# A change to a kernel

A Trainium2 kernel in raw Bass. Each change is traced through the code before it is run; then its result is given, and at the end why.

## The inputs

From the reference program:

~~~python
D_MODEL = 1024
BATCH = 1
SEQ = 256
DEPTH = 2
N_MIXERS = 2
N_DIFF = (DEPTH + 1) // 2
N_RET = DEPTH // 2
DA_HEADS = 8
DA_HEAD_DIM = 64
DA_V_DIM = 2 * DA_HEAD_DIM
Q_BLOCK = 128
RET_HEADS = 4
RET_DK = 256
RET_DV = 512
RET_CHUNK = 128
N_EXPERTS = 64
TOP_K = 8
N_GROUPS = 8
TOPK_GROUPS = 4
EXPERT_FF = 256
SHARED_FF = 256
ROUTED_SCALE = 2.5
DISPATCH_BLOCK = 128
EPS = 1e-6
kernel_name = "hybrid_diffattn_retnet_moe_adaln"
_drawn_inputs = setup_inputs
def setup_inputs(seed: int = 0) -> dict:
    key = jax.random.key(seed)
    ks = jax.random.split(key, 25)
    D, F, SF, E = D_MODEL, EXPERT_FF, SHARED_FF, N_EXPERTS
    nrm = lambda k, shape, s: jax.random.normal(k, shape, jnp.float32) * s
    gain = lambda k, shape: 1.0 + 0.02 * jax.random.normal(k, shape, jnp.float32)
    ret_in = 2 * RET_HEADS * RET_DK + 2 * RET_HEADS * RET_DV
    return {
        "x": nrm(ks[0], (BATCH, SEQ, D), 1.0),
        "c": nrm(ks[1], (BATCH, D), 1.0),
        "norm_mix": gain(ks[2], (DEPTH, D)),
        "norm_ffn": gain(ks[3], (DEPTH, D)),
        "ada_w": nrm(ks[4], (DEPTH, D, 6 * D), 0.5 * D ** -0.5),
        "ada_b": nrm(ks[5], (DEPTH, 6 * D), 0.02),
        "da_w_in": nrm(ks[6], (N_DIFF, D, 6 * DA_HEADS * DA_HEAD_DIM), D ** -0.5),
        "da_w_out": nrm(ks[7], (N_DIFF, DA_HEADS * DA_V_DIM, D), (DA_HEADS * DA_V_DIM) ** -0.5),
        "da_lq1": nrm(ks[8], (N_DIFF, DA_HEAD_DIM), 0.1),
        "da_lk1": nrm(ks[9], (N_DIFF, DA_HEAD_DIM), 0.1),
        "da_lq2": nrm(ks[10], (N_DIFF, DA_HEAD_DIM), 0.1),
        "da_lk2": nrm(ks[11], (N_DIFF, DA_HEAD_DIM), 0.1),
        "da_subln": gain(ks[12], (N_DIFF, DA_V_DIM)),
        "ret_w_in": nrm(ks[13], (N_RET, D, ret_in), D ** -0.5),
        "ret_w_out": nrm(ks[14], (N_RET, RET_HEADS * RET_DV, D), (RET_HEADS * RET_DV) ** -0.5),
        "ret_gn": gain(ks[15], (N_RET, RET_HEADS * RET_DV)),
        "router_w": nrm(ks[16], (DEPTH, D, E), D ** -0.5),
        "router_b": nrm(ks[17], (DEPTH, E), 0.01),
        "exp_w1": nrm(ks[18], (DEPTH, E, D, F), D ** -0.5),
        "exp_w3": nrm(ks[19], (DEPTH, E, D, F), D ** -0.5),
        "exp_w2": nrm(ks[20], (DEPTH, E, F, D), F ** -0.5),
        "sh_w1": nrm(ks[21], (DEPTH, D, SF), D ** -0.5),
        "sh_w3": nrm(ks[22], (DEPTH, D, SF), D ** -0.5),
        "sh_w2": nrm(ks[23], (DEPTH, SF, D), SF ** -0.5),
        "final_norm": gain(ks[24], (D,)),
    }
def setup_inputs(seed=0):
    import zlib
    import numpy as np
    out = dict(_drawn_inputs(seed))
    spreads = {}
    factors = {'da_lk1': 4.382, 'da_lq2': 4.776, 'ret_gn': 6.727, 'final_norm': 2.847}
    for name, (base, spread) in spreads.items():
        noise = np.random.default_rng([zlib.crc32(name.encode()), seed]).standard_normal(out[name].shape)
        drawn = base * np.exp(spread * noise) if base else spread * noise
        out[name] = __import__('jax').numpy.asarray(drawn.astype(out[name].dtype))
    for name, factor in factors.items():
        out[name] = (out[name] * factor).astype(out[name].dtype)
    return out
~~~

## The kernel

This version passes the check below. Parts that the changes do not touch are left out, as marked.

~~~python
import math
from contextlib import ExitStack
import concourse.bass as bass
from concourse import mybir
F32 = mybir.dt.float32
BF16 = mybir.dt.bfloat16
F32R = mybir.dt.float32r
I32 = mybir.dt.int32
ALU = mybir.AluOpType
ACT = mybir.ActivationFunctionType
AX_X = mybir.AxisListType.X
P = 128
EPS = 1e-6
# ... lines 14 to 18 left out
GROUPS, TOPG, TOPK = 8, 4, 8
# ... lines 20 to 40 stand in the diff
    return order, moe
def trunk(nc, x, c, norm_mix, norm_ffn, ada_w, ada_b, da_w_in, da_w_out, da_lq1, da_lk1, da_lq2, da_lk2,
          da_subln, ret_w_in, ret_w_out, ret_gn, router_w, router_b, exp_w1, exp_w3, exp_w2,
          sh_w1, sh_w3, sh_w2, final_norm, out):
    _, T, D = x.shape
    TC, KD = T // P, D // P
# ... lines 47 to 54 left out
    order, MOE0 = plan_stream()
# ... lines 56 to 58 left out
    with ExitStack() as ctx:
        def sb(name, shape, dt=F32):
            return ctx.enter_context(nc.sbuf_tensor(name, shape, dt))
# ... lines 62 to 65 left out
        def sem(name):
            return ctx.enter_context(nc.semaphore(name))
        ring, ring_r = zip(*(sb2(f"ring{i}", 2 * TW) for i in range(RING // 2)))
        X = sb("X", [P, TC, D])
# ... lines 70 to 72 left out
        mods, mods_r = sb2("mods", 6 * D)
        gains = mods[:, :].rearrange("p (s d) -> p s d", s=6)
        hT_full = mods[:, 0:2 * D].rearrange("p (k t) -> p k t", k=KD)
        hT_lo = mods_r[:, 0:2 * D].rearrange("p (k t) -> p k t", k=KD)
        arena, arena_r = sb2("arena", 12288)
# ... lines 78 to 88 left out
        before = sb("before", [P, GROUPS, GROUPS])
# ... lines 90 to 92 left out
        cb = sb("cb", [P, KD, 32])
# ... lines 94 to 98 left out
        gn = sb("gn", [P, 16])
        rw = sb("rw", [P, KD, DEPTH * E])
        rb = sb("rb", [P, DEPTH, E])
        soft = sb("soft", [P, 3, 2 * DA_HEADS, 2])
        decay = sb("decay", [P, RET_HEADS, T])
# ... lines 104 to 109 stand in the diff
        brow0 = arena[:, 6912:7424].rearrange("p (s n) -> p s n", s=2)
        nrow0 = arena[:, 7424:7680].rearrange("p (s n) -> p s n", s=1)
# ... lines 112 to 117 stand in the diff
        lprod = arena[:, 11520:11648].rearrange("p (i n) -> p i n", i=2)
# ... lines 119 to 132 left out
        high = {("mix_in", 0): (mods_r[:, 3 * D:5 * D], HH_r[:, 0:2 * D]),
# ... lines 134 to 137 left out
                ("shared", 1): (arena_r[:, 10240:12288], arena_r[:, 3072:5120])}
        first_high = (mods_r[:, 3 * D:5 * D], HH_r[:, 0:2 * D], arena_r[:, 10240:12288])
        def high_of(key):
            kind, l, i = key
            return first_high[i] if (kind, l) == ("mix_in", 1) and i < 3 else high[kind, l][i % 2]
# ... lines 143 to 149 stand in the diff
        S = arena_r[:, 5120:5376]
# ... lines 151 to 193 left out
        third = [HH[:, 0:TW], HH[:, TW:2 * TW], mods[:, 0:TW], mods[:, TW:2 * TW], arena[:, 10240:10240 + TW], arena[:, 6784:6784 + TW]]
        third_w13 = [HH[:, :], mods[:, 0:2 * TW]]
        landed = [sem(f"landed{i}") for i in range(RING)]
        third_in = [sem(f"third_in{t}") for t in range(6)]
# ... lines 198 to 203 stand in the diff
        ada_done, bank_rows_read, rows_ready, row0_ready = (
            sem(n) for n in ("ada_done", "bank_rows_read", "rows_ready", "row0_ready"))
        mod_T_in = [sem(f"mod_T_in{n}") for n in range(4)]
        w_hi, w_lo, rw_rounded, rw_split, oT_full, oT_hi, oT_split = (
# ... lines 208 to 215 stand in the diff
        o_meansq, o_root, o_normed, o_turned, oT_unused = (
            sem(n) for n in ("o_meansq", "o_root", "o_normed", "o_turned", "oT_ready"))
        o_sumsq = sem("o_sumsq")
        lam_sums, lam_exp = sem("lam_sums"), sem("lam_exp")
        decay_arg, decay_exp, decay_ready = sem("decay_arg"), sem("decay_exp"), sem("decay_ready")
        out_done, first_rows_out, x_new = sem("out_done"), sem("first_rows_out"), sem("x_new")
        part_hi, rest_ready, part_mid, parts_ready = (sem(n) for n in ("part_hi", "rest_ready", "part_mid", "parts_ready"))
        scoresT_ready, weights_ready = sem("scoresT_ready"), sem("weights_ready")
        logits_done, scores_ready, chosen_ready, ranks_done, route_ready = (
            sem(n) for n in ("logits_done", "scores_ready", "chosen_ready", "ranks_done", "route_ready"))
        at_rank_ready, experts_placed, limits_ready = (sem(n) for n in ("at_rank_ready", "experts_placed", "limits_ready"))
        sh_up, sh_silu, sh_ready, sh_down = (sem(n) for n in ("sh_up", "sh_silu", "sh_ready", "sh_down"))
        U = [{n: sem(f"{n}{l}") for n in (
# ... lines 229 to 232 left out
        routed_done = sem("routed_done")
# ... lines 234 to 257 left out
            eng.wait_ge(landed[n % RING], 16 * loads[n])
# ... lines 259 to 271 stand in the diff
            hi, lo = high_of(key), slot_r(where[key])
            if key[0] == "mix_out":
# ... lines 274 to 346 left out
        def _(pool):
            steps = [0]
            def step(ins):
                ins.then_inc(pool_step, 1)
                steps[0] += 1
                pool.wait_ge(pool_step, steps[0])
# ... lines 353 to 397 left out
                                         pattern=[[1, GROUPS], [-1, GROUPS]], channel_multiplier=0))
# ... lines 399 to 405 stand in the diff
            def spread(l, s, done):
                pool.dma_start(gains[:, s, :], mod_dram[l, s:s + 1, :].broadcast_to([P, D])).then_inc(done, 16)
            def turn_mods(l, first):
                pool.dma_start(mod_T[:, l, first:first + 2, :],
                               mod_dram[l, first:first + 2].rearrange("s (p k) -> p s k", k=KD)
                               ).then_inc(mod_T_in[2 * l + first // 3], 16)
# ... lines 412 to 414 left out
            for q in range(4):
                pool.dma_start(browB[32 * q:32 * q + 1, :, :],
                               ada_b[1:2].rearrange("a (s q n) -> q a s n", s=6, q=4)[q]).then_inc(rowsB_in, 16)
                for i, g in enumerate((norm_mix, norm_ffn)):
                    pool.dma_start(nrowB[32 * q:32 * q + 1, i, :], g[1:2, 256 * q:256 * (q + 1)]).then_inc(rowsB_in, 16)
# ... lines 420 to 422 left out
            for q in range(4):
                pool.dma_start(browA[32 * q:32 * q + 1, :, :],
                               ada_b[0:1].rearrange("a (s q n) -> q a s n", s=6, q=4)[q, :, 2:5]).then_inc(rowsA_in, 16)
                pool.dma_start(row5[32 * q:32 * q + 1, 0, :], ada_b[0:1, 5 * D + 256 * q:5 * D + 256 * (q + 1)]).then_inc(rowsA_in, 16)
                pool.dma_start(nrowA[32 * q:32 * q + 1, 0, :], norm_ffn[0:1, 256 * q:256 * (q + 1)]).then_inc(rowsA_in, 16)
# ... lines 428 to 434 left out
                pool.dma_start(rb[:, l, :], router_b[l:l + 1, :].broadcast_to([P, E])).then_inc(late_consts_in, 16)
# ... lines 436 to 452 stand in the diff
                nc.gpsimd.iota(limits[:, :, 1, :], pattern=[[0, STEPS], [SLOTS // 2, 7]], base=SLOTS // 2, channel_multiplier=0,
                               allow_small_or_imprecise_dtypes=True).then_inc(limits_ready, 1)
                if l == 1:
                    pool.wait_ge(x_new, 6)
                    pool.dma_start(gains[:, 4, :], final_norm.rearrange("(a d) -> a d", a=1).broadcast_to([P, D])
                                   ).then_inc(last_gain, 16)
# ... lines 459 to 461 left out
                with pool.Fori(0, STEPS) as it:
                    for kind in range(2):
# ... lines 464 to 466 left out
                        with pool.Fori(0, n) as i:
# ... lines 468 to 479 left out
                            for j in range(2):
                                for tc in range(TC):
# ... lines 482 to 485 left out
                                    else:
                                        ins = nc.gpsimd.tensor_scalar(
                                            Pg[:, tc, :].rearrange("p (b j s) -> p j b s", b=2, j=2)[:, j],
                                            slot_no[:, 0:SLOTS // 2].unsqueeze(1).to_broadcast([P, 2, SLOTS // 2]),
# ... lines 490 to 499 stand in the diff
            act.dma_start(X[:, :, :], x[0].rearrange("(c p) d -> p c d", p=P)).then_inc(x_in, 16)
            act.wait_ge(c_in, 16)
            nc.scalar.activation(cs[:, :], cT[:, :], ACT.Silu).then_inc(c_silu, 1)
            def release(k):
                act.sem_inc(tiles_used, k)
            norms = [0]
            def load_root_table():
                nc.scalar.activation(lexp[:, 0:1], ident[:, 0:1], ACT.Sqrt)
            def norm_stats():
                n = norms[0]
                if n in (2, 4):
                    load_root_table()
                for tc in range(TC):
                    if n == 0:
                        act.wait_ge(x_in, 16)
                    else:
# ... lines 516 to 523 stand in the diff
                by_act, by_dve = ((0, 2, 3), (1,)) if n == 0 else ((0, 2), (1, 3))
                def evict(m):
                    act.wait_ge(h_turned, 4 * n + m + 1)
                    for kk in range(2):
                        k = 2 * m + kk
                        ins = nc.scalar.activation(hT_full[:, k, :], banks[m][:, T * kk:T * kk + T], ACT.Identity,
                                                   scale=mod_T[:, n // 2, 3 * (n % 2) + 1, k:k + 1],
                                                   bias=mod_T[:, n // 2, 3 * (n % 2), k:k + 1])
                    ins.then_inc(hT_act, 1)
                def round_high(m):
                    if m in by_act:
                        act.wait_ge(hT_act, (2 * n + 1 if n else 0) + by_act.index(m) + 1)
                    else:
                        act.wait_ge(hT_dve, (2 * n - 1 if n else 0) + by_dve.index(m) + 1)
                    nc.scalar.copy(hT_hi[:, 2 * m:2 * m + 2, :], hT_full[:, 2 * m:2 * m + 2, :]).then_inc(hT_rounded, 1)
# ... lines 539 to 547 left out
            def round_w(*key):
                if key in split:
                    arrived(act, where[key])
                    nc.scalar.copy(high_of(key), slot(where[key])).then_inc(w_hi, 1)
            norm_stats()
            for hd in range(RET_HEADS):
                log_g = math.log1p(-(2.0 ** (-5.0 - hd)))
                act.wait_ge(decay_arg, hd + 1)
                nc.scalar.activation(decay[:, hd, :], decay[:, hd, :], ACT.Exp, scale=log_g).then_inc(decay_exp, 1)
            for s in range(2):
                act.wait_ge(ada_done, s + 1)
# ... lines 559 to 570 left out
            def mixer_out(l, i):
                act.wait_ge(out_done, (0 if l == 0 else 4) + i + 1)
                release(1)
# ... lines 574 to 590 stand in the diff
# ... lines 591 to 607 left out
                with act.Fori(0, STEPS) as it:
                    for kind in range(2):
                        n = act.value_load(npass[0:1, bass.ds(it * 2 + kind, 1)], min_val=1, max_val=(4, 8)[kind])
                        F = (256, P)[kind]
                        with act.Fori(0, n):
                            g = act.snap(unit, min_val=0, max_val=254)
                            act.wait_ge(u["gathered"], g * 2 + 1)
                            for k in range(4):
# ... lines 616 to 619 left out
                                ins = nc.scalar.activation(to, got, ACT.Identity,
                                                           scale=mod_T[:, l, 4, k:k + 1], bias=mod_T[:, l, 3, k:k + 1])
# ... lines 622 to 637 left out
            def square_o(n):
                act.wait_ge(o_ready, n + 1)
                if n >= 2:
                    act.wait_ge(o_sumsq, n - 1)
                nc.scalar.activation(da_junk[:, n % 2, :], da_o[:, n % 2, n // 2, :], ACT.Square,
                                     accum_out=ss[:, DA_HEADS * (n % 2) + n // 2:DA_HEADS * (n % 2) + n // 2 + 1]
                                     ).then_inc(o_sumsq, 1)
# ... lines 645 to 649 left out
            def evict_proj0(i):
                part = i // 3
# ... lines 652 to 655 left out
            def exps(n):
                W = P * (1 + n % 2)
                act.wait_ge(s_ready, n + 1)
                for m in range(2):
                    nc.scalar.activation(da_s[:, n % 2, m, 0:W], da_s[:, n % 2, m, 0:W], ACT.Exp, scale=0.125,
                                         bias=soft[:, 0, n, m:m + 1], accum_out=soft[:, 1, n, m:m + 1]).then_inc(exp_done, 1)
            def release_ada(k):
                act.wait_ge(ada_done, 2 + k + 1)
                release(4)
# ... lines 665 to 668 left out
            for part in range(3):
# ... lines 670 to 673 left out
                if part >= 1:
                    square_o(n - 1)
                evict_proj0(i + 1)
# ... lines 677 to 687 stand in the diff
                square_o(n + 2)
            evict_proj0(11)
# ... lines 690 to 696 stand in the diff
                                     ).then_inc(oT_full, 1)
            def round_oT(m):
                act.wait_ge(oT_full, m + 1)
                nc.scalar.copy(da_oT[:, 512 * m:512 * m + 512], oT_full_at[0][:, 512 * m:512 * m + 512]).then_inc(oT_hi, 1)
            evict_aT(13)
            exps(15)
            load_root_table()
# ... lines 704 to 722 stand in the diff
            evict_oT(3)
# ... lines 724 to 740 stand in the diff
                else:
                    evict_proj(ret_sg[:, 2 * (i - 16):2 * (i - 16) + 2, :], ACT.Silu)
                round_w("mix_in", 1, i + 2)
            def keep_head(hd):
                for qb in range(TC):
# ... lines 746 to 749 left out
                    nc.scalar.activation(ret_junk, banks[5 + qb][:, :], ACT.Square, accum_out=ss[:, n:n + 1]).then_inc(o_sumsq, 1)
# ... lines 751 to 764 left out
            nc.scalar.activation(rs[:, 0:8], ss[:, 0:8], ACT.Sqrt).then_inc(o_root, 1)
# ... lines 766 to 773 left out
            round_w("mix_out", 1, 0)
            evict_proj1(23)
            round_w("mix_out", 1, 1)
# ... lines 777 to 786 stand in the diff
                act.wait_ge(h_ready, 2 * 4 + tc + 1)
# ... lines 788 to 790 left out
        def _(pe):
            def ada(l, s, bank):
                tiles = [where["ada", l, 4 * s + q] for q in range(4)]
                for k in range(KD):
                    if k % 2 == 0:
                        arrived(pe, tiles[k // 2])
                    for q in range(4):
                        ins = nc.tensor.matmul(bank[32 * q:32 * q + 32, :],
                                               cb[:, k, :], tile_out(tiles[k // 2])[:, k % 2, 256 * q:256 * q + 256],
                                               start=(k == 0), stop=(k == KD - 1))
                ins.then_inc(ada_done, 1)
# ... lines 802 to 844 left out
            def mix_out(l, i, tiles, src):
# ... lines 846 to 859 left out
                ins.then_inc(out_done, 1)
            def da_oT_of(ch, tc):
                return [x[:, T * ch + P * tc:T * ch + P * tc + P] for x in (da_oT, oT_lo[0])]
            def ret_yT_of(ch, tc):
# ... lines 864 to 872 stand in the diff
# ... lines 873 to 909 left out
                w = tile_out(where["shared", l, 2])
# ... lines 911 to 1036 left out
            def later(k):
                bank_read(turns.index(("ada", k)) - 2)
                ada(*LATER[k], ada_bank[k][:, 0:256])
# ... lines 1040 to 1078 left out
            for part in range(3):
                n, i = 4 * part, 3 * part + 3
# ... lines 1081 to 1083 left out
                second_half(i)
# ... lines 1085 to 1096 stand in the diff
                scores(n + 4)
                scores(n + 5)
                second_half(i + 2)
# ... lines 1100 to 1113 stand in the diff
                    for tc in range(TC):
# ... lines 1115 to 1121 left out
            turn_o(1)
# ... lines 1123 to 1136 stand in the diff
                i = 16 + j
                if m == 0:
                    w_there("mix_in", 1, i)
# ... lines 1140 to 1212 left out
        def _(dve):
            steps = [0]
            def step(ins):
# ... lines 1216 to 1232 stand in the diff
                norms[0] += 1
# ... lines 1234 to 1237 left out
            def evict_hT():
                n = norms[0] - 1
                def evict(m):
                    dve.wait_ge(h_turned, 4 * n + m + 1)
# ... lines 1242 to 1246 left out
                    ins.then_inc(hT_dve, 1)
                def low(m):
                    dve.wait_ge(hT_rounded, 4 * n + m + 1)
# ... lines 1250 to 1260 left out
            def update_x(gate, done):
                for tc in range(TC):
# ... lines 1263 to 1267 left out
                    ins = nc.vector.tensor_tensor(X[:, tc, :], X[:, tc, :], h[:, tc, :], ALU.add).then_inc(x_new, 1)
# ... lines 1269 to 1271 left out
            def moe(l):
# ... lines 1273 to 1275 left out
                low_part("shared", l, 1)
                def rest_part(tc):
                    dve.wait_ge(part_hi, TC * l + tc + 1)
                    nc.vector.tensor_tensor(h[:, tc, :], h[:, tc, :], parts[:, tc, 0, :], ALU.subtract).then_inc(rest_ready, 1)
# ... lines 1280 to 1287 stand in the diff
                step(nc.vector.tensor_tensor(choice, score, rb[:, l:l + 1, :].to_broadcast([P, TC, E]), ALU.add))
# ... lines 1289 to 1404 left out
                dve.wait_ge(gates_in, (32, 48)[l])
# ... lines 1406 to 1408 left out
            dve.wait_ge(ada_done, 2)
            step(nc.vector.tensor_tensor(mrow0[:, 1, :], banks[4][:, 256:512], brow0[:, 1, :], ALU.add))
            nc.vector.scalar_tensor_tensor(out=mrow0[:, 1, :], in0=mrow0[:, 1, :], scalar=1.0, in1=nrow0[:, 0, :],
                                           op0=ALU.add, op1=ALU.mult).then_inc(row0_ready, 1)
            nc.vector.tensor_tensor(mrow0[:, 0, :], banks[4][:, 0:256], brow0[:, 0, :], ALU.add).then_inc(row0_ready, 1)
            dve.wait_ge(rows0_turned, 1)
# ... lines 1415 to 1436 stand in the diff
            nc.vector.tensor_reduce(lsum[:, :], lprod, AX_X, ALU.add).then_inc(lam_sums, 1)
            nc.vector.tensor_scalar(subs[:, :], subg[:, :], 1.0 - LAM_INIT, None, ALU.mult)
            dve.wait_ge(lam_exp, 1)
            step(nc.vector.tensor_tensor(nlam[:, :], lexp[:, 1:2], lexp[:, 0:1], ALU.subtract))
            step(nc.vector.tensor_scalar(nlam[:, :], nlam[:, :], -LAM_INIT, None, ALU.add))
            def finish_a(n):
# ... lines 1443 to 1449 left out
                nc.vector.scalar_tensor_tensor(out=da_a[:, n % 2, 0:W], in0=da_s[:, n % 2, 1, 0:W], scalar=soft[:, 2, n, 1:2],
                                               in1=da_a[:, n % 2, 0:W], op0=ALU.mult, op1=ALU.add).then_inc(a_ready, 1)
# ... lines 1452 to 1454 left out
            def mask_scores(n):
# ... lines 1456 to 1467 left out
                nc.vector.tensor_scalar(soft[:, 0, n, :], soft[:, 0, n, :], -0.125, None, ALU.mult).then_inc(s_ready, 1)
# ... lines 1469 to 1472 left out
            for part in range(3):
                n, i = 4 * part, 3 * part + 4
                finish_a(n)
                low_part("mix_in", 0, i)
                finish_a(n + 1)
                mask_scores(n + 2)
                keep_o(n)
# ... lines 1480 to 1491 stand in the diff
                keep_o(n + 3)
# ... lines 1493 to 1497 left out
            def mean_squares(some, items):
                dve.wait_ge(o_sumsq, items)
                nc.vector.tensor_scalar(some(ss), some(ss), 1.0 / P, EPS, ALU.mult, ALU.add).then_inc(o_meansq, 1)
            def normalize_o(some, heads, nth):
                dve.wait_ge(o_root, nth)
                step(nc.vector.reciprocal(some(rs), some(rs)))
                for tc in range(TC):
                    o = da_o[:, tc, heads, :]
                    ins = nc.vector.tensor_tensor(o, o, some(rs)[:, tc, :].unsqueeze(2).to_broadcast([P, o.shape[1], P]), ALU.mult)
                ins.then_inc(o_normed, 1)
            def low_oT(m):
                dve.wait_ge(oT_hi, m + 1)
# ... lines 1510 to 1529 stand in the diff
            low_oT(3)
            low_part("mix_out", 0, 2)
            low_part("mix_out", 0, 3)
            split_rw(0)
            dve.wait_ge(gates_in, 16)
# ... lines 1535 to 1540 stand in the diff
                dve.wait_ge(scored, DA_ITEMS + hd + 1)
                if hd >= 1:
                    dve.wait_ge(pv_done, DA_ITEMS + 2 * hd)
                nc.vector.scalar_tensor_tensor(out=ret_s[:, 0:T], in0=banks[0][:, 0:T], scalar=RET_DK ** -0.5,
                                               in1=decay[:, hd, :], op0=ALU.mult, op1=ALU.mult)
                nc.vector.scalar_tensor_tensor(out=ret_s[:, T:T + P], in0=banks[0][:, T:T + P], scalar=RET_DK ** -0.5,
                                               in1=decay[:, hd, 0:P], op0=ALU.mult, op1=ALU.mult).then_inc(s_ready, 1)
# ... lines 1548 to 1592 left out
            for i in range(4, 8):
                low_part("mix_out", 1, i)
            split_rw(1)
# ... lines 1596 to 1606 stand in the diff
_OUTS = [((1, 256, 1024), "float32")]
def kernel(**inputs):
# ... lines 1609 to 1614 left out
    for name in _INS:
        a = _np.ascontiguousarray(inputs[name])
        arrays[f"in_{name}_dram"] = a
        args.append(nc.dram_tensor(f"in_{name}_dram", a.shape, _mybir.dt.from_np(a.dtype), kind="ExternalInput").ap())
    for i, (shape, dtype) in enumerate(_OUTS):
        dt = _mybir.dt.from_np(_np.dtype(dtype))
        args.append(nc.dram_tensor(f"out_{i}_dram", shape, dt, kind="ExternalOutput").ap())
# ... lines 1622 to 1625 left out
~~~

## The check

Each version is built for the chip and then run in the instruction-level simulator with its race detector on. The run must end, and the outputs must be finite and agree with the reference within bounds. A version can fail by a data race, a semaphore race, a deadlock, NaN or inf, wrong values, a read of memory that it has not written, or a refusal by the build. The simulator fills memory that was never written with NaN and refuses most reads of bytes that still belong to an earlier tile.

## Change 1, to the kernel above

~~~diff
--- before.py
+++ after.py
@@ -20,21 +20,22 @@
 ROUTED_SCALE = 2.5
 FAR = 1e30
 FIRST = 65536.0
-LATER = [(0, 2), (0, 3), (0, 4)] + [(1, s) for s in range(6)] + [(0, 5)]
+LATER = [(0, 2), (0, 3), (0, 4), (1, 0), (1, 1), (1, 4), (0, 5), (1, 2), (1, 3), (1, 5)]
 MIX0 = [kind * 4 + part for part in range(4) for kind in range(3)]
 def plan_stream():
     later = [[("ada", l, 4 * s + q) for q in range(4)] for l, s in LATER]
     order = [("ada", 0, i) for i in range(8)]
     for i in range(12):
         order.append(("mix_in", 0, i))
-        if i >= 3 and i % 3 < 2:
-            order += later[2 * (i // 3) - 2 + i % 3]
-    order += sum(later[6:9], [])
-    order += [("mix_out", 0, i) for i in range(4)] + later[9]
+        if i >= 3 and i % 3 == 0:
+            order += later[i // 3 - 1]
+    order += sum(later[3:6], [])
+    order += [("mix_out", 0, i) for i in range(4)] + later[6]
     order += [("shared", 0, i) for i in range(3)] + [("pad",)]
     moe = {0: len(order)}
     order += [("expert", 0, i) for i in range(132)]
-    order += [("mix_in", 1, i) for i in range(24)] + [("mix_out", 1, i) for i in range(8)]
+    order += later[7] + later[8]
+    order += [("mix_in", 1, i) for i in range(24)] + [("mix_out", 1, i) for i in range(8)] + later[9]
     order += [("shared", 1, i) for i in range(3)] + [("pad",)]
     moe[1] = len(order)
     order += [("expert", 1, i) for i in range(132)]
@@ -104,6 +105,7 @@
         ret_s = sb("ret_s", [P, T + P])
         ss = sb("ss", [P, 16])
         rs = sb("rs", [P, 16])
+        eps = sb("eps", [P, 1])
         banks = [ctx.enter_context(nc.psum_tensor(f"bank{i}", [P, 512], F32)) for i in range(8)]
         mod_dram = nc.dram_tensor("mod_dram", [DEPTH, 6, D], F32, kind="Internal").ap()
         mrow0 = arena[:, 6144:6656].rearrange("p (s n) -> p s n", s=2)
@@ -112,6 +114,8 @@
         browA = mods[:, 2 * D:2 * D + 768].rearrange("p (s n) -> p s n", s=3)
         row5 = mods[:, 5 * D + 512:5 * D + 768].rearrange("p (s n) -> p s n", s=1)
         nrowA = mods[:, 5 * D:5 * D + 256].rearrange("p (s n) -> p s n", s=1)
+        row5_1 = mods[:, 5 * D + 512:5 * D + 768].rearrange("p (s n) -> p s n", s=1)
+        rows23 = arena[:, 2048:2560].rearrange("p (s n) -> p s n", s=2)
         browB = arena[:, 8192:9728].rearrange("p (s n) -> p s n", s=6)
         nrowB = arena[:, 9728:10240].rearrange("p (s n) -> p s n", s=2)
         lvec = arena[:, 11264:11520].rearrange("p (i n) -> p i n", i=4)
@@ -143,7 +147,7 @@
         rw_hi = arena_r[:, 8192:9216].rearrange("p (k m) -> p k m", k=KD)
         rw_lo = arena_r[:, 9216:10240].rearrange("p (k m) -> p k m", k=KD)
         da_junk = mods[:, 5 * D + 256:5 * D + 512].rearrange("p (b d) -> p b d", b=2)
-        ret_junk = cb.rearrange("p k m -> p (k m)").bitcast(BF16)
+        ret_junk = mods[:, 5 * D:5 * D + 256].bitcast(BF16)
         parts = arena[:, 0:3072].bitcast(BF16).rearrange("p (c r d) -> p c r d", c=TC, r=3)
         xg = arena[:, 8832:9856].rearrange("p (k n) -> p k n", k=KD)
         y = arena_r[:, 3072:5120].rearrange("p (r d) -> p r d", r=2)
@@ -198,6 +202,7 @@
         tiles_used = sem("tiles_used")
         c_in, consts_in, late_consts_in, x_in = sem("c_in"), sem("consts_in"), sem("late_consts_in"), sem("x_in")
         rows0_in, rowsA_in, rowsB_in = sem("rows0_in"), sem("rowsA_in"), sem("rowsB_in")
+        rows23_in, row5_1_in = sem("rows23_in"), sem("row5_1_in")
         pool_consts, pool_step = sem("pool_consts"), sem("pool_step")
         rows_zero = sem("rows_zero")
         c_silu, cb_ready = sem("c_silu"), sem("cb_ready")
@@ -208,8 +213,8 @@
             sem(n) for n in ("w_hi", "w_lo", "rw_rounded", "rw_split", "oT_full", "oT_hi", "oT_split"))
         rows0_turned, rows_stored = sem("rows0_turned"), sem("rows_stored")
         gates_in, gate1_in, last_gain = sem("gates_in"), sem("gate1_in"), sem("last_gain")
-        sumsq, meansq, root, h_ready, h_turned, hT_act, hT_dve, hT_rounded, hT_split = (
-            sem(n) for n in ("sumsq", "meansq", "root", "h_ready", "h_turned", "hT_act", "hT_dve", "hT_rounded", "hT_split"))
+        eps_set, sumsq, root, h_ready, h_turned, hT_act, hT_dve, hT_rounded, hT_split = (
+            sem(n) for n in ("eps_set", "sumsq", "root", "h_ready", "h_turned", "hT_act", "hT_dve", "hT_rounded", "hT_split"))
         proj_done, proj_out = sem("proj_done"), sem("proj_out")
         scored, s_ready, exp_done, a_ready, a_turned, aT_ready, pv_done, o_ready = (
             sem(n) for n in ("scored", "s_ready", "exp_done", "a_ready", "a_turned", "aT_ready", "pv_done", "o_ready"))
@@ -259,13 +264,13 @@
         turns = [("proj", i) for i in range(3)]
         for i in range(3, 12):
             turns.append(("proj", i))
-            if i % 3 < 2:
-                turns.append(("ada", 2 * (i // 3) - 2 + i % 3))
-        turns += [("ada", k) for k in range(6, 9)]
+            if i % 3 == 0:
+                turns.append(("ada", i // 3 - 1))
+        turns += [("ada", k) for k in range(3, 6)]
         proj0_bank = {i: banks[7 * (n % 2)] for n, (kind, i) in enumerate(turns) if kind == "proj"}
         proj1_bank = {i: banks[3 + ((i + 1) % 4 if i < 16 else (i + 1) % 2)] for i in range(24)}
         ada_bank = {k: banks[7 * (n % 2)] for n, (kind, k) in enumerate(turns) if kind == "ada"}
-        ada_bank[9] = banks[4]
+        ada_bank.update({6: banks[4], 7: banks[3], 8: banks[4], 9: banks[4]})
         split = [("mix_in", 0, i) for i in range(12)] + [("mix_out", 0, i) for i in range(4)] + [("shared", 0, i) for i in range(2)]
         split += [("mix_in", 1, i) for i in range(24)] + [("mix_out", 1, i) for i in range(8)] + [("shared", 1, i) for i in range(2)]
         def parts_of(key):
@@ -399,7 +404,8 @@
             nc.gpsimd.memset(ret_s[:, :], 0.0).then_inc(pool_consts, 1)
             def store_rows(l, first, count, ready):
                 pool.wait_ge(rows_ready, ready)
-                rows = browB[:, first:first + count, :] if l == 1 else row5 if first == 5 else browA[:, first - 2:first - 2 + count, :]
+                rows = (browA if (l, first) == (0, 2) else row5 if (l, first) == (0, 5) else rows23 if (l, first) == (1, 2)
+                        else row5_1 if (l, first) == (1, 5) else browB[:, first:first + count, :])
                 for q in range(4):
                     pool.dma_start(mod_dram[l, first:first + count].rearrange("s (q n) -> q s n", q=4)[q:q + 1],
                                    rows[32 * q:32 * q + 1, :, :]).then_inc(rows_stored, 16)
@@ -436,17 +442,21 @@
             pool.dma_start(gn[:, :], ret_gn.rearrange("a (c p) -> p (a c)", p=P), allow_slow_non_contiguous=True
                            ).then_inc(late_consts_in, 16)
             store_rows(0, 2, 3, 3)
-            store_rows(1, 0, 6, 9)
-            pool.wait_ge(rows_stored, 128)
+            store_rows(1, 0, 2, 5)
+            store_rows(1, 4, 1, 6)
+            pool.wait_ge(rows_stored, 192)
             turn_mods(0, 3)
             spread(0, 2, gates_in)
             turn_mods(1, 0)
-            turn_mods(1, 3)
-            store_rows(0, 5, 1, 10)
-            pool.wait_ge(rows_stored, 192)
+            store_rows(0, 5, 1, 7)
+            pool.wait_ge(rows_stored, 256)
             spread(0, 5, gates_in)
             for l in range(DEPTH):
                 u = U[l]
+                if l == 1:
+                    store_rows(1, 5, 1, 10)
+                    pool.wait_ge(rows_stored, 384)
+                    spread(1, 5, gates_in)
                 pool.wait_ge(chosen_ready, l + 1)
                 nc.gpsimd.iota(limits[:, :, 0, :], pattern=[[0, STEPS], [SLOTS, 7]], base=SLOTS, channel_multiplier=0,
                                allow_small_or_imprecise_dtypes=True)
@@ -490,10 +500,18 @@
                                             rk[:, m:m + 1], None, ALU.is_equal)
                             ins.then_inc(u["onehot_ready"], 1)
                 if l == 0:
+                    pool.wait_ge(routed_done, 2)
+                    for q in range(4):
+                        pool.dma_start(rows23[32 * q:32 * q + 1, :, :],
+                                       ada_b[1:2].rearrange("a (s q n) -> q a s n", s=6, q=4)[q, :, 2:4]).then_inc(rows23_in, 16)
                     pool.wait_ge(x_new, 4)
+                    for q in range(4):
+                        pool.dma_start(row5_1[32 * q:32 * q + 1, 0, :], ada_b[1:2, 5 * D + 256 * q:5 * D + 256 * (q + 1)]
+                                       ).then_inc(row5_1_in, 16)
+                    store_rows(1, 2, 2, 9)
+                    pool.wait_ge(rows_stored, 320)
+                    turn_mods(1, 3)
                     spread(1, 2, gate1_in)
-                    pool.wait_ge(out_done, 12)
-                    spread(1, 5, gates_in)
         @block.scalar
         def _(act):
             act.dma_start(cT[:, :], c.rearrange("o (p k) -> p (o k)", k=KD)).then_inc(c_in, 16)
@@ -516,8 +534,10 @@
                         act.wait_ge(x_new, TC * (n - 1) + tc + 1)
                     nc.scalar.activation(h[:, tc, :], X[:, tc, :], ACT.Square, accum_out=ss[:, tc:tc + 1]
                                          ).then_inc(sumsq, 1)
-                act.wait_ge(meansq, n + 1)
-                nc.scalar.activation(rs[:, 0:TC], ss[:, 0:TC], ACT.Sqrt).then_inc(root, 1)
+                    if n == 0:
+                        act.wait_ge(eps_set, 1)
+                    act.wait_ge(sumsq, TC * n + tc + 1)
+                    nc.scalar.activation(rs[:, tc:tc + 1], ss[:, tc:tc + 1], ACT.Sqrt, scale=1.0 / D, bias=eps[:, 0:1]).then_inc(root, 1)
                 norms[0] += 1
             def evict_hT():
                 n = norms[0] - 1
@@ -574,17 +594,13 @@
                 round_w("mix_out", l, i + 2)
             def round_rw(l):
                 act.wait_ge(late_consts_in, 16 * 5)
-                act.wait_ge(rows_stored, 128)
+                act.wait_ge(rows_stored, 192)
                 nc.scalar.copy(rw_hi, rw[:, :, :]).then_inc(rw_rounded, 1)
             def moe(l):
-                if l == 1:
-                    load_root_table()
-                round_w("shared", l, 0)
                 norm_stats()
                 round_w("shared", l, 1)
                 nc.scalar.activation(lexp[:, 0:1], ident[:, 0:1], ACT.Sigmoid)
-                if l == 0:
-                    release_ada(9)
+                release_ada(6 if l == 0 else 9)
                 evict_hT()
                 def part_high(tc):
                     nc.scalar.copy(parts[:, tc, 0, :], h[:, tc, :]).then_inc(part_hi, 1)
@@ -677,11 +693,10 @@
                 evict_aT(n + 1)
                 exps(n + 3)
                 square_o(n)
-                release_ada(2 * part)
+                release_ada(part)
                 evict_proj0(i + 2)
                 evict_aT(n + 2)
                 square_o(n + 1)
-                release_ada(2 * part + 1)
                 evict_aT(n + 3)
                 exps(n + 4)
                 exps(n + 5)
@@ -690,7 +705,7 @@
             evict_aT(12)
             exps(14)
             square_o(11)
-            release_ada(6)
+            release_ada(3)
             def evict_oT(m):
                 act.wait_ge(o_turned, m + 1)
                 nc.scalar.activation(oT_full_at[0][:, 512 * m:512 * m + 512], oT_bank[m][:, :], ACT.Copy, scale=subs[:, 0:1]
@@ -704,19 +719,21 @@
             act.wait_ge(o_meansq, 1)
             nc.scalar.activation(early(rs), early(ss), ACT.Sqrt).then_inc(o_root, 1)
             square_o(12)
-            release_ada(7)
+            release_ada(4)
             evict_aT(14)
             square_o(13)
             round_w("mix_out", 0, 0)
             evict_aT(15)
-            release_ada(8)
+            evict_oT(0)
+            round_oT(0)
+            release_ada(5)
             square_o(14)
+            evict_oT(1)
+            round_oT(1)
+            square_o(15)
             round_w("mix_out", 0, 1)
-            for m in range(3):
-                evict_oT(m)
-            square_o(15)
-            for m in range(3):
-                round_oT(m)
+            evict_oT(2)
+            round_oT(2)
             act.wait_ge(o_meansq, 2)
             nc.scalar.activation(last_heads(rs), last_heads(ss), ACT.Sqrt).then_inc(o_root, 1)
             mixer_out(0, 0)
@@ -724,17 +741,22 @@
             round_oT(3)
             mixer_out(0, 1)
             round_rw(0)
-            for i in range(2, 4):
-                mixer_out(0, i)
+            mixer_out(0, 2)
+            round_w("shared", 0, 0)
+            mixer_out(0, 3)
             moe(0)
             round_w("mix_in", 1, 0)
             norm_stats()
+            release_ada(7)
+            release_ada(8)
             evict_hT()
             round_w("mix_in", 1, 1)
             def evict_proj1(i):
                 if i < 4:
                     evict_proj(qT[:, 2 * i:2 * i + 2, :])
                 elif i < 8:
+                    if i == 4:
+                        act.wait_ge(rows_stored, 320)
                     evict_proj(kT[:, 2 * (i - 4):2 * (i - 4) + 2, :])
                 elif i < 16:
                     evict_proj(ret_v[:, :, 256 * (i - 8):256 * (i - 7)])
@@ -777,10 +799,13 @@
             for i in range(2):
                 mixer_out(1, i)
             round_yT(3)
-            for i in range(2, 8):
+            for i in range(2, 7):
                 mixer_out(1, i)
                 if i == 5:
                     round_rw(1)
+            load_root_table()
+            round_w("shared", 1, 0)
+            mixer_out(1, 7)
             moe(1)
             norm_stats()
             for tc in range(TC):
@@ -864,9 +889,9 @@
                 at = T * (ch % 2) + P * tc
                 return [ret_yT[:, ch // 2 % 2, ch // 4, at:at + P], oT_lo[1][:, T * ch + P * tc:T * ch + P * tc + P]]
             def moe(l):
-                if l == 0:
-                    pe.wait_ge(x_new, 1)
-                    ada(*LATER[9], ada_bank[9][:, 0:256])
+                k = (6, 9)[l]
+                pe.wait_ge(x_new, 4 * l + 1)
+                ada(*LATER[k], ada_bank[k][:, 0:256])
                 turn_h()
                 pe.wait_ge(rw_split, l + 1)
                 for k in range(KD):
@@ -1085,12 +1110,11 @@
                 attend(n)
                 turn_a(n + 1)
                 scores(n + 3)
-                later(2 * part)
+                later(part)
                 first_half(i + 1)
                 attend(n + 1)
                 second_half(i + 1)
                 turn_a(n + 2)
-                later(2 * part + 1)
                 first_half(i + 2)
                 attend(n + 2)
                 turn_a(n + 3)
@@ -1100,14 +1124,14 @@
                 attend(n + 3)
             turn_a(12)
             scores(14)
-            later(6)
+            later(3)
             attend(12)
             turn_a(13)
             scores(15)
-            later(7)
+            later(4)
             attend(13)
             turn_a(14)
-            later(8)
+            later(5)
             attend(14)
             def turn_o(m):
                 for hh in range(2):
@@ -1123,14 +1147,19 @@
             turn_o(2)
             attend(15)
             pe.wait_ge(o_ready, DA_ITEMS)
-            pe.wait_ge(bank_rows_read, 9)
+            pe.wait_ge(bank_rows_read, 6)
             for i in range(4):
                 mix_out(0, i, 4, da_oT_of)
                 if i == 0:
                     pe.wait_ge(o_normed, 2)
                     turn_o(3)
             moe(0)
+            ada(*LATER[7], ada_bank[7][:, 0:256])
+            pe.wait_ge(x_new, 3)
+            ada(*LATER[8], ada_bank[8][:, 0:256])
+            pe.wait_ge(bank_rows_read, 8)
             turn_h()
+            pe.wait_ge(bank_rows_read, 9)
             for i in range(16):
                 project(1, i, token_major=(i >= 8))
             def gate_half(j, m):
@@ -1216,17 +1245,44 @@
                 ins.then_inc(dve_step, 1)
                 steps[0] += 1
                 dve.wait_ge(dve_step, steps[0])
+            nc.vector.memset(eps[:, :], EPS).then_inc(eps_set, 1)
             dve.wait_ge(c_silu, 1)
             nc.vector.tensor_copy(cb[:, :, :], cs[:, :].unsqueeze(2).to_broadcast([P, KD, 32])).then_inc(cb_ready, 1)
+            def later_rows(k):
+                l, sec = LATER[k]
+                if k == 0:
+                    dve.wait_ge(rowsA_in, 16 * 12)
+                if k == 3:
+                    dve.wait_ge(rowsB_in, 16 * 12)
+                if k == 7:
+                    dve.wait_ge(rows23_in, 16 * 4)
+                if k == 9:
+                    dve.wait_ge(row5_1_in, 16 * 4)
+                if l == 0:
+                    row = row5[:, 0, :] if sec == 5 else browA[:, sec - 2, :]
+                else:
+                    row = row5_1[:, 0, :] if sec == 5 else rows23[:, sec - 2, :] if sec in (2, 3) else browB[:, sec, :]
+                dve.wait_ge(ada_done, 2 + k + 1)
+                nc.vector.tensor_tensor(row, ada_bank[k][:, 0:256], row, ALU.add).then_inc(bank_rows_read, 1)
+                dve.wait_ge(bank_rows_read, k + 1)
+                if sec % 3 == 1:
+                    gain = nrowA[:, 0, :] if l == 0 else nrowB[:, sec // 3, :]
+                    nc.vector.scalar_tensor_tensor(out=row, in0=row, scalar=1.0, in1=gain,
+                                                   op0=ALU.add, op1=ALU.mult).then_inc(rows_ready, 1)
+                else:
+                    dve.sem_inc(rows_ready, 1)
             norms = [0]
             def norm_root(last=False):
                 n = norms[0]
-                dve.wait_ge(sumsq, TC * (n + 1))
-                nc.vector.tensor_scalar(ss[:, 0:TC], ss[:, 0:TC], 1.0 / D, EPS, ALU.mult, ALU.add).then_inc(meansq, 1)
-                dve.wait_ge(root, n + 1)
-                step(nc.vector.reciprocal(rs[:, 0:TC], rs[:, 0:TC]))
-                if not last:
-                    for tc in range(TC):
+                for tc in range(TC):
+                    if n == 2 and tc == 1:
+                        later_rows(7)
+                    dve.wait_ge(root, TC * n + tc + 1)
+                    step(nc.vector.reciprocal(rs[:, tc:tc + 1], rs[:, tc:tc + 1]))
+                    if last:
+                        nc.vector.scalar_tensor_tensor(out=h[:, tc, :], in0=X[:, tc, :], scalar=rs[:, tc:tc + 1],
+                                                       in1=gains[:, 4, :], op0=ALU.mult, op1=ALU.mult).then_inc(h_ready, 1)
+                    else:
                         nc.vector.tensor_scalar(h[:, tc, :].rearrange("t (k p) -> t k p", k=KD),
                                                 X[:, tc, :].rearrange("t (p k) -> t k p", k=KD), rs[:, tc:tc + 1], None, ALU.mult
                                                 ).then_inc(h_ready, 1)
@@ -1280,8 +1336,7 @@
                 def low_rest_part(tc):
                     dve.wait_ge(part_mid, TC * l + tc + 1)
                     return nc.vector.tensor_tensor(parts[:, tc, 2, :], h[:, tc, :], parts[:, tc, 1, :], ALU.subtract)
-                if l == 0:
-                    later_rows(9)
+                later_rows(6 if l == 0 else 9)
                 dve.wait_ge(scores_ready, l + 1)
                 dve.wait_ge(late_consts_in, 16 * 5)
                 step(nc.vector.tensor_copy(score, banks[2][:, T:2 * T].rearrange("p (c l e) -> p c l e", c=TC, l=DEPTH)[:, :, l, :]))
@@ -1415,22 +1470,6 @@
             nc.vector.tensor_copy(mod_T[:, 0, 0:2, :], banks[5][:, 0:2 * KD].rearrange("p (s k) -> p s k", s=2)
                                   ).then_inc(mod_T_in[0], 1)
             evict_hT()
-            def later_rows(k):
-                l, sec = LATER[k]
-                if k == 0:
-                    dve.wait_ge(rowsA_in, 16 * 12)
-                if k == 3:
-                    dve.wait_ge(rowsB_in, 16 * 12)
-                row = browB[:, sec, :] if l == 1 else row5[:, 0, :] if sec == 5 else browA[:, sec - 2, :]
-                dve.wait_ge(ada_done, 2 + k + 1)
-                nc.vector.tensor_tensor(row, ada_bank[k][:, 0:256], row, ALU.add).then_inc(bank_rows_read, 1)
-                dve.wait_ge(bank_rows_read, k + 1)
-                if sec % 3 == 1:
-                    gain = nrowA[:, 0, :] if l == 0 else nrowB[:, sec // 3, :]
-                    nc.vector.scalar_tensor_tensor(out=row, in0=row, scalar=1.0, in1=gain,
-                                                   op0=ALU.add, op1=ALU.mult).then_inc(rows_ready, 1)
-                else:
-                    dve.sem_inc(rows_ready, 1)
             low_part("mix_in", 0, 1)
             dve.wait_ge(consts_in, 16 * 5)
             step(nc.vector.tensor_tensor(lprod, lvec[:, 0:4:2, :], lvec[:, 1:4:2, :], ALU.mult))
@@ -1480,12 +1519,11 @@
                 mask_scores(n + 3)
                 low_part("mix_in", 0, i + 1)
                 finish_a(n + 2)
-                later_rows(2 * part)
+                later_rows(part)
                 keep_o(n + 1)
                 finish_a(n + 3)
                 if i + 2 < 12:
                     low_part("mix_in", 0, i + 2)
-                later_rows(2 * part + 1)
                 keep_o(n + 2)
                 mask_scores(n + 4)
                 mask_scores(n + 5)
@@ -1510,20 +1548,21 @@
                 nc.vector.tensor_tensor(oT_lo[0][:, 512 * m:512 * m + 512], oT_full_at[0][:, 512 * m:512 * m + 512],
                                         da_oT[:, 512 * m:512 * m + 512], ALU.subtract).then_inc(oT_split, 1)
             mean_squares(early, DA_ITEMS - 4)
-            later_rows(6)
+            later_rows(3)
             finish_a(14)
             keep_o(13)
-            later_rows(7)
+            later_rows(4)
             finish_a(15)
             dve.wait_ge(o_ready, DA_ITEMS - 4)
             normalize_o(early, slice(0, DA_HEADS - 2), 1)
             keep_o(14)
-            later_rows(8)
+            later_rows(5)
             low_part("mix_out", 0, 0)
+            low_oT(0)
             keep_o(15)
+            low_oT(1)
             mean_squares(last_heads, DA_ITEMS)
-            for m in range(3):
-                low_oT(m)
+            low_oT(2)
             dve.wait_ge(o_ready, DA_ITEMS)
             normalize_o(last_heads, slice(DA_HEADS - 2, DA_HEADS), 2)
             low_part("mix_out", 0, 1)
@@ -1535,6 +1574,7 @@
             update_x(2, ((first_rows_out, 1), (out_done, 4)))
             moe(0)
             norm_root()
+            later_rows(8)
             low_part("mix_in", 1, 0)
             evict_hT()
             def mask_ret(hd):
@@ -1596,11 +1636,8 @@
             dve.wait_ge(gate1_in, 16)
             update_x(2, ((first_rows_out, 2), (out_done, 12)))
             moe(1)
+            dve.wait_ge(last_gain, 16)
             norm_root(last=True)
-            dve.wait_ge(last_gain, 16)
-            for tc in range(TC):
-                nc.vector.scalar_tensor_tensor(out=h[:, tc, :], in0=X[:, tc, :], scalar=rs[:, tc:tc + 1], in1=gains[:, 4, :],
-                                               op0=ALU.mult, op1=ALU.mult).then_inc(h_ready, 1)
 _INS = ["x", "c", "norm_mix", "norm_ffn", "ada_w", "ada_b", "da_w_in", "da_w_out", "da_lq1", "da_lk1", "da_lq2",
         "da_lk2", "da_subln", "ret_w_in", "ret_w_out", "ret_gn", "router_w", "router_b", "exp_w1", "exp_w3",
         "exp_w2", "sh_w1", "sh_w3", "sh_w2", "final_norm"]
~~~

### Trace

1. Hunks in order.
- `LATER` and `plan_stream` reorder the ada tiles. Layer 1 sections 2, 3 and 5 move behind the layer 0 experts and the layer 1 mixer.
- `eps`, `row5_1`, `rows23`, `rows23_in`, `row5_1_in` and `eps_set` are new; `meansq` goes. `ret_junk` moves from `cb` to `mods[5D:5D+256]`.
- `turns` and `ada_bank` are renumbered; k=7 takes bank 3, and k=6, 8 and 9 take bank 4.
- Pool: the store order, the `rows_stored` values, and late loads of rows.
- ACT: Sqrt per token chunk with scale and bias; releases, oT evictions and shared rounding move.
- PE: fewer `later` calls, new ada calls around `moe`.
- DVE: `later_rows` moves up, `norm_root` runs per chunk, `low_oT` is interleaved.

2. Stream positions. Before the experts: 8 + 12 + 12 + 12 + 4 + 4 + 4 = 56, formerly 68. Layer 1: 56 + 132 = 188, then 8 + 24 + 8 + 4 + 4 = 236, as before. The change at the first start is 12. `RING` is left out, but 56, 68 and 236 all leave 8 modulo 12, and 132 is a multiple of 12, consistent with a ring of 12. The alignment closes only for such a ring.

3. Can ACT wait for a tile that its own releases must admit? `round_w("mix_in", 1, 0)` needs position 196 before `release_ada(7)`. With 12 slots that needs 185 positions freed, and the experts end at 188. The next `round_w("mix_in", 1, 1)` comes after both ada releases. `round_w("shared", 1, 0)` needs position 232, hence 221 positions freed; after `mixer_out(1, 6)` there are 196 + 24 + 7 = 227. `round_w("shared", 1, 1)` needs 222, and 228 exist. No cycle with 12 slots.

4. Counts of `rows_ready`: k=0..2 give 3, k=3,4 give 5, k=5 gives 6, k=6 gives 7, k=7,8 give 9, k=9 gives 10. The Pool calls ask for 3, 5, 6, 7, 9 and 10. Each `store_rows` issues four DMAs of 16: 64, 128, 192, then 256, 320, 384. Every Pool wait asks for the full total issued so far, so partial DMA completions cannot meet it.

5. Does `round_rw(0)` overwrite rows still needed? `rw_hi` covers arena 8192:9216, and `browB` starts there. At 192, sections 0, 1 and 4 are stored. Sections 2, 3 and 5 of layer 1 now use `rows23` and `row5_1`. `nrowB` is in `rw_lo`, but `sec % 3 == 1` uses it only for k=4 and 5, both before the `rows_ready` value behind 192.

6. `rows23` is arena 2048:2560, inside `parts`. Pool waits `routed_done` 2 before writing it. DVE waits `rows23_in` 64 at k=7. The later overwrite is guarded by ACT `rows_stored, 320` before i=4, where `kT` starts. Could that wait hang? 320 needs k=7 and k=8, done by DVE in and after `norm_root` n=2; PE issues both ada calls before `turn_h`. The first is ahead of the projections, and the second waits `x_new` 3 and the arrival of its tiles. It ends.

7. PE at the start of layer 1. `ada(*LATER[7])` writes bank 3, which `turn_h` reuses for m=3. `pe.wait_ge(bank_rows_read, 8)` stands before `turn_h`, and DVE reads k=7 between chunks 0 and 1. PE needs nothing of chunk 1 before then. Bank 4 is written after `x_new` 3, and `bank_rows_read, 9` precedes the projections. The last expert use of bank 3 is left out.

8. `row5_1` is mods 5D+512:5D+768. Its DMA follows `x_new` 4, when DVE has read the layer 0 gate from `gains[:, 5]`. `ret_junk` takes 512 bf16, which is 256 words at 5D, disjoint from it. The spread of section 5 overwrites both, but waits for `rows_ready` 10 and `rows_stored` 384. k=9 follows PE's `x_new` 5, itself behind the mixer output and the `o_sumsq` chain. `cb` must now survive to k=9, and `ret_junk` no longer touches it.

9. Gates: `gates_in` reaches 16, 32 and 48 in the order (0,2), (0,5), (1,5), matching `(32, 48)[l]`. Pool reaches the third before waiting `chosen_ready` 2; DVE calls `later_rows(9)` before making the choice. No cycle.

10. Norms. ACT waits `sumsq` TC·n+tc+1 after each Square, so the Sqrt reads a landed accumulator. The skill's VectorE page warns that a ScalarE accumulator is read stale without a semaphore; this wait answers it. `eps` is set once, with `eps_set` awaited at n=0. `scale=1.0 / D` with bias EPS equals the old arithmetic. `root` totals TC per norm, and DVE waits TC·n+tc+1. Reciprocal goes through `step`. In the last norm DVE writes `h` chunk 0 while ACT may square into chunk 1; the chunks are disjoint. `last_gain` needs only `x_new` 6.

11. Layer 0 tail banks. Turns now give proj 11 n=14 in bank 0, ada 3 in bank 7, ada 4 in bank 0, ada 5 in bank 7; formerly the last ada was in bank 0. PE order matches: `later(part)` stands between `second_half(i)` and `first_half(i + 1)`. `bank_rows_read, 6` guards `mix_out`. Whether `oT_bank` includes bank 7 is left out, so the parity change is an open point.

12. Do the interleaved oT steps hang? DVE `low_oT(1)` before `keep_o(15)` needs ACT `round_oT(1)`, behind `square_o(14)`, which DVE's `keep_o(14)` has supplied. PE issues `turn_o(0)` to `turn_o(2)` before `attend(15)`, with `aT` 15 already evicted by ACT. ACT `release_ada(5)` needs only an earlier PE ada. It progresses.

13. `da_oT` and `oT_lo[0]` are now written while `attend(15)` may still read. Their placement is in left-out lines. Likewise `high_of(("shared", 1, 0))`, arena 10240:12288, is written while PE may run `mix_out(1, 7)`; `mixer_out(1, 6)` covers its alternating partner, but the place of `ret_yT` and `oT_lo[1]` is left out. Rounding order stays that of `split`: mix_out 7, then shared 0.

14. Weighing: the printed counts, waits and order agree, and no certain fault appears. The riskiest access is `rows23` over the `parts` and `kT` bytes, closed by `routed_done` 2 and `act.wait_ge(rows_stored, 320)`. The forecast is a pass; if it fails, an overlay race from steps 11 or 13 is the likeliest form.

Verdict before the run: it passes the check (chance of passing: 70 in 100).

### Result

The version passed the check. It also gave the right result on a Trainium2 chip.

## Why change 1 passed

A near version failed with a data race:

~~~text
RaceCondition: Single-core race (core 0)
WRITE(arena) without proper synchronization with prior op READ(arena) that updates rows_stored to 272, but this WRITE only waited on rows_stored >= 256. The prior op is SDMA packets on SWDGE queue 0 (qPoolDynamic) engines 0,1,2,3,4,5,6,7,8,9,10,11,12,13,14,15 (#70 on engine 0).
Prior Instruction I-1397 :  PL DMACopy wait:S[rows_ready]>=9 out=[dt.float32@mod_dram_set+8192:[[1024, 2], [1, 1], [1, 256]]] in=[dt.float32@arena_set+2048:[[12288, 1], [256, 2], [1, 256]]] queue=qPoolDynamic mode=Copy oob_is_err=True cce_op=AluOpType.bypass single_packet=False ant_dge_precooked=False  update:S[rows_stored]+=16
[cut]
~~~

From that version to this one:

~~~diff
--- before.py
+++ after.py
@@ -148,5 +148,5 @@
         rw_lo = arena_r[:, 9216:10240].rearrange("p (k m) -> p k m", k=KD)
         da_junk = mods[:, 5 * D + 256:5 * D + 512].rearrange("p (b d) -> p b d", b=2)
-        ret_junk = cb.rearrange("p k m -> p (k m)").bitcast(BF16)
+        ret_junk = mods[:, 5 * D:5 * D + 256].bitcast(BF16)
         parts = arena[:, 0:3072].bitcast(BF16).rearrange("p (c r d) -> p c r d", c=TC, r=3)
         xg = arena[:, 8832:9856].rearrange("p (k n) -> p k n", k=KD)
@@ -756,4 +756,6 @@
                     evict_proj(qT[:, 2 * i:2 * i + 2, :])
                 elif i < 8:
+                    if i == 4:
+                        act.wait_ge(rows_stored, 320)
                     evict_proj(kT[:, 2 * (i - 4):2 * (i - 4) + 2, :])
                 elif i < 16:
~~~

The tightest place is the arena overlay. `rows23` is `arena[:, 2048:2560]`, and `store_rows(1, 2, 2, 9)` reads it by four Pool DMAs that carry `rows_stored` from 256 to 320. The layer 1 projections later write those bytes, likely the `kT` evictions. This version puts `act.wait_ge(rows_stored, 320)` before i = 4, so all four reads have completed before the first `kT` write.

The near version lacked that line. Its message names exactly this read: `arena_set+2048`, wait `rows_ready>=9`, an update to 272, the first of the four. The overwriting access had waited only for 256. The message does not print the writer; ACT's `kT` eviction is likely, since the missing ACT wait is the only differing line that bears on `arena`. The other differing line moves `ret_junk` from `cb` to `mods`, and neither of those is the tensor that the message names.

The rule comes from the message and the DMA page: a DMA's read of SBUF is finished for others once its full semaphore increment has been waited for; an earlier total does not show it.

The wait does not hang. The stores need k = 7 and k = 8. PE issues both before `turn_h()`, and DVE handles k = 7 inside its `norm_root()` and k = 8 in `later_rows(8)` right after it, ahead of the evictions. At i = 4 the total issued is 320. The next store needs `rows_ready` 10, so no other increments can meet the wait.

The trace in hindsight. The forecast was right. Step 6 decided it and named the same overlay and closing line; step 4 supplies the count.

At least three steps hold a false statement. Step 12: "DVE `low_oT(1)` before `keep_o(15)`"; only `low_oT(0)` precedes it, and `low_oT(1)` follows. Step 10: "`last_gain` needs only `x_new` 6"; Pool also passes `rows_stored` 384 and `chosen_ready` 2 first. Neither creates a cycle. Step 2: "The alignment closes only for such a ring"; 56, 68 and 236 differ by multiples of 12 and 132 is one too, so a ring of 6 or 4 would align as well.

Step 2 guessed a ring of 12, and step 3 rests on it. Steps 7, 11 and 13 left bank 3's expert use, `oT_bank` and the `da_oT`, `ret_yT` and `oT_lo` overlays open. The check met no race there, and the chip result was right, though one right run does not prove the order.

To carry over. When rows are parked in a shared arena and stored by DMA later than before, find the next writer of those bytes and check that it is ordered, by its own engine's wait or through another engine's, behind the store's full count, not the previous total.
